# A change to a kernel

A Trainium2 kernel in Tile. Each change is traced through the code before it is run; then its result is given, and at the end why.

## The inputs

From the reference program:

~~~python
D_MODEL = 1024
BATCH = 1
SEQ = 256
DEPTH = 1
CHUNK = 64
N_MOD = 6
EPS = 1e-6
M_HEADS = 4
M_QK_DIM = 128
M_V_DIM = 256
M_QK_WIDTH = M_HEADS * M_QK_DIM
M_V_WIDTH = M_HEADS * M_V_DIM
CONV_WIDTH = 4
A_HEADS = 8
Q_LORA = 384
KV_LORA = 256
QK_NOPE = 128
QK_ROPE = 64
V_HEAD = 128
A_V_WIDTH = A_HEADS * V_HEAD
ROPE_THETA = 10000.0
Q_BLOCK = 128
N_BRANCHES = 2
IN_SIZES = (M_QK_WIDTH, M_QK_WIDTH, M_V_WIDTH, M_V_WIDTH, M_HEADS, M_HEADS,
            Q_LORA, KV_LORA, QK_ROPE, N_BRANCHES * D_MODEL)
D_IN = sum(IN_SIZES)
IN_SPLIT_POINTS = tuple(sum(IN_SIZES[:i + 1]) for i in range(len(IN_SIZES) - 1))
N_GROUPS = 4
EXPERTS_PER_GROUP = 8
N_EXPERTS = N_GROUPS * EXPERTS_PER_GROUP
TOP_K = 2
D_EXPERT = 256
MOE_BLOCK = 128
HEAD_DIM = 64
BLOCK_Q = 128
RMS_EPS = 1e-6
NEG_INF = -1e30
TINY = 1e-30
FOX_HEADS = 4
FORGET_BIAS_INIT = 3.0
DIL_WINDOWS = (128, 512, 2048)
DIL_RATES = (1, 4, 16)
DIL_HEADS_PER_GROUP = 2
NSA_HEADS = 6
NSA_KV_GROUPS = 2
NSA_SEL_TOPK = 8
def setup_inputs(seed=0):
    out = dict(first_inputs(seed))
    for name, value in second_inputs(seed + 1).items():
        if name != "x":
            out[name + "_2"] = value
    return out
def setup_inputs(seed=0):
    import zlib
    import numpy as np
    out = dict(_drawn_inputs(seed))
    spreads = {}
    factors = {'mod_b': 3.111,
     'norm1_g': 8.0,
     'conv_b': 8.0,
     'igate_b': 8.0,
     'fgate_b': 6.259,
     'q_norm_g': 8.0,
     'kv_norm_g': 8.0,
     'norm2_g': 5.02,
     'b_group': 8.0,
     'b_router': 8.0,
     'norm1_g_2': 6.038,
     'cmp_pe_2': 8.0,
     'norm2_g_2': 3.609,
     'conv_b_2': 5.184,
     'final_g_2': 2.786}
    for name, (base, spread) in spreads.items():
        noise = np.random.default_rng([zlib.crc32(name.encode()), seed]).standard_normal(out[name].shape)
        drawn = base * np.exp(spread * noise) if base else spread * noise
        out[name] = __import__('jax').numpy.asarray(drawn.astype(out[name].dtype))
    for name, factor in factors.items():
        out[name] = (out[name] * factor).astype(out[name].dtype)
    return out
~~~

## The kernel

This version passes the check below. Parts that the changes do not touch are left out, as marked.

~~~python
import numpy as np
from contextlib import ExitStack
import concourse.bass as bass
import concourse.tile as tile
from concourse import mybir
import concourse._compat as _compat
def _quiet(msg, *args, **kwargs):
    pass
_compat.warn_once_per_call_stack = _quiet
_compat.log.warn_once_per_call_stack = _quiet
F32 = mybir.dt.float32
F32R = mybir.dt.float32r
I32 = mybir.dt.int32
AF = mybir.ActivationFunctionType
OP = mybir.AluOpType
AX = mybir.AxisListType
PSUM = bass.MemoryType.PSUM
P = 128
T = 256
D = 1024
KD = D // P
EPS = 1e-6
BIG = -1e30
TINY = 1e-30
# ... lines 25 to 33 stand in the diff
PUMP0 = 2
PUMP1 = 1
PUMP = 1
LATE = 2
CAT = 4
SPLIT = 512
# ... lines 40 to 45 left out
def _cols(w, parts):
    return np.concatenate([w[:, a:b] for a, b in parts], axis=1)
def _tiles(w):
    K, N = w.shape
    return w.reshape(K // P, P, N // P, P).transpose(2, 1, 0, 3).reshape(N // P, P, K)
def _kblk(w, kb):
    K, N = w.shape
    return w.reshape(K // (P * kb), kb, P, N).transpose(0, 2, 1, 3).reshape(K // (P * kb), P, kb * N)
def _pad(w, n):
    return _kblk(np.concatenate([w, np.zeros((w.shape[0], n - w.shape[1]), w.dtype)], axis=1), KD)[0]
def _col(v):
    return v.reshape(-1, P).T
def _group(t, n):
    a, p, f = t.shape
    return t.reshape(a // n, n, p, f).transpose(0, 2, 1, 3).reshape(a // n, p, n * f)
COLS = {}
ROWS = {}
def _layout(parts, where):
    at = 0
# ... lines 65 to 68 left out
def tables():
# ... lines 70 to 101 left out
    for q, tt in enumerate((t0, t1)):
        out2.append((f"cval{q}", np.tile((ends <= tt).astype(f), (1, 6))))
    out2.append(("hsel", np.stack([(i // NCMP == h).astype(f) for h in range(6)], axis=1)))
    return tuple([(n, np.ascontiguousarray(a, dtype=f)) for n, a in o] for o in (first, out, tri, trig, out2))
def arrange(x, c, mod_w, mod_b, norm1_g, w_in, conv_w, conv_b, igate_b, fgate_b, q_norm_g, kv_norm_g,
# ... lines 107 to 112 left out
    at = dict(q=0, k=512, v=1024, o=2048, i=3072, f=3076, cq=3080, ckv=3464, kr=3720, g=3784)
    kr, kr1, kr2 = (at["kr"], at["kr"] + 64), (at["kr"], at["kr"] + 32), (at["kr"] + 32, at["kr"] + 64)
    p1 = _cols(w1, [(3080, 3464), (3464, 3720), kr, kr2, kr1, (0, 1024)])
    a = {}
    a["xT"] = x[0].reshape(T, KD, P).transpose(2, 1, 0).reshape(P, KD * T)
    half = np.concatenate([np.r_[512 * j:512 * j + 512, 1024 + 512 * j:1536 + 512 * j] for j in range(2)])
    a["mod0"] = mod_w[0][:, half].reshape(4, 2, P, 2, 1024).transpose(3, 0, 2, 1, 4).reshape(8, P, 2048)
    a["mod1"] = mod_w[0][:, 2048:4096].reshape(KD, P, 2048)
    a["mod2"] = mod_w[0][:, 4096:].reshape(4, 2, P, 2, 1024).transpose(3, 0, 2, 1, 4).reshape(8, P, 2048)
# ... lines 122 to 124 left out
    a["win_og"] = _group(_tiles(_cols(w1, [(2048, 3072), (3784, 5832)])), 2)
    uq = w_uq[0].reshape(384, 8, 192)
    rope = uq[:, :, 128:]
    a["uq"] = _group(_tiles(np.concatenate([
        uq[:, :, :128].reshape(384, 1024), rope.reshape(384, 512),
        np.concatenate([rope[:, :, 32:], rope[:, :, :32]], axis=2).reshape(384, 512)], axis=1)), 4)
    ukv = w_ukv[0].reshape(256, 8, 256)
    a["uk"] = _group(_tiles(ukv[:, :, :128].reshape(256, 1024)), 8)
    a["uv"] = _kblk(ukv[:, :, 128:].reshape(256, 1024), 2)
    bm, ba = _tiles(w_branch_m[0]), _tiles(w_branch_a[0])
# ... lines 135 to 142 stand in the diff
    acols = [(S["kc"], S["kc"] + 256), (S["qa"], S["qa"] + 512), (S["qb"], S["qb"] + 768)] + qc + [
        (S["ksl"], S["ksl"] + 128), (S["kwn"], S["kwn"] + 128), (S["g"], S["g"] + 3072)]
    tl = _tiles(_cols(w2, acols))
# ... lines 146 to 152 left out
    for n, w in (("ck1", cmp_k_w1_2), ("cv1", cmp_v_w1_2)):
        a[n] = w[0].reshape(2, 8, P, 256).transpose(0, 2, 1, 3).reshape(2, P, 2048)
    pc = w_pc_2[0].reshape(6, 64, D)
# ... lines 156 to 160 left out
    a["dn"] = _kblk(w_down_2[0], 2)
    sm = [("n2", _col(norm2_g[0])), ("cw", np.concatenate([_col(conv_w[0, j]) for j in range(4)], axis=1)),
          ("cb", _col(conv_b[0])), ("qg", _col(q_norm_g[0])), ("kvg", _col(kv_norm_g[0])),
          ("fg", _col(final_norm_g)), ("n12", _col(norm1_g_2[0])), ("n22", _col(norm2_g_2[0])), ("b2", _col(bcol2)),
          ("pe", cmp_pe_2[0].reshape(16, P).T),
# ... lines 166 to 186 left out
class Prog:
    def __init__(self, tc, I, O):
        self.tc, self.nc, self.I, self.O = tc, tc.nc, I, O
        self.where, self.rwhere = {}, {}
    def pool(self, es, name, bufs, side="left", space=None):
        kw = dict(name=name, bufs=bufs, reuse_waits="tile")
        if space is not None:
            kw["space"] = space
        else:
            kw["side"] = side
        return es.enter_context(self.tc.tile_pool(**kw))
# ... lines 198 to 200 left out
    def co(self, name, a=0, n=None):
        at, w = COLS[name]
        return self.where[name][:, at + a:at + a + (w - a if n is None else n)]
    def ro(self, name, a=0, n=None):
        at, w = ROWS[name]
        return self.rwhere[name][:, at + a:at + a + (w - a if n is None else n)]
# ... lines 207 to 212 left out
    def rows(self, pool, name, names, queue=None):
        n = self.I[name].shape[1]
        t = pool.tile([P, n], F32, name=name, tag=name)
# ... lines 216 to 235 stand in the diff
        hi = self.spl.tile([P, SPLIT], F32R, name="whi", tag="whi")[:, :F]
        lo = self.spl.tile([P, SPLIT], F32R, name="wlo", tag="wlo")[:, :F]
        nc.scalar.copy(hi, src)
        nc.vector.tensor_tensor(out=lo, in0=src, in1=hi.bitcast(F32), op=OP.subtract)
        return hi, lo
    def tile_a(self, src, act, outs):
        K = src.shape[-1] // P
        ah, al = act
        mm = self.nc.tensor.matmul
        where = {k: (out, k == k0, k == k1 - 1) for out, k0, k1 in outs for k in range(k0, k1)}
        for h0 in range(0, K, SPLIT // P):
            ks = range(h0, min(K, h0 + SPLIT // P))
            hi, lo = self.split(src[:, h0 * P:(ks[-1] + 1) * P])
            for k in ks:
                out, first, last = where[k]
                s = slice((k - h0) * P, (k - h0 + 1) * P)
                mm(out, hi[:, s], ah[:, k], start=first, stop=False)
                mm(out, hi[:, s], al[:, k], start=False, stop=False)
            for k in ks:
                out, first, last = where[k]
                s = slice((k - h0) * P, (k - h0 + 1) * P)
                mm(out, lo[:, s], ah[:, k], start=False, stop=last)
    def tile_b(self, src, N, act, k0, outs, first, last):
        mm = self.nc.tensor.matmul
        ah, al = act
        kb = src.shape[-1] // N
        step = max(1, SPLIT // N)
        for j in range(0, kb, step):
            n = min(step, kb - j)
            hi, lo = self.split(src[:, j * N:(j + n) * N])
# ... lines 266 to 283 left out
        for _ in range(3):
# ... lines 285 to 288 left out
    def sumsq1(self, ps, src, i, n, tmp, scale=1.0):
# ... lines 290 to 292 left out
        nc.scalar.activation(sq, src, AF.Square, scale=scale)
        j = 32 * (i % nt)
        nc.tensor.matmul(ps[j:j + 32, :T], self.co("ones", 0, 32), sq, start=i < nt, stop=i >= n - nt)
    def sumsq(self, ps, src, ks, tmp, scale=None):
# ... lines 297 to 299 left out
    def sumcol(self, ps, parts, col, tmp):
        nc = self.nc
        sb = []
        for part, nt, n in parts:
            sb.append(tmp.tile([P, T], F32, name="sqs", tag="x", bufs=5))
            nc.scalar.copy(sb[-1][:32 * nt], part[:32 * nt, :T])
        for i, (part, nt, n) in enumerate(parts):
# ... lines 307 to 309 left out
        for i, (part, nt, n) in enumerate(parts):
            s = slice(2 * i, 2 * i + 2)
            nc.vector.tensor_scalar(out=col[:, s], in0=ps[:, s], scalar1=float(n * EPS), scalar2=None, op0=OP.add)
    def few(self, src, w, width, n, psum, tmp):
        nc = self.nc
        nt = P // width
        part = psum("m", 1)
# ... lines 317 to 328 left out
            self.nc.tensor.matmul(ps[:, q * P:(q + 1) * P], col[:, q:q + 1].to_broadcast([P, P]), self.co("ident"),
                                  start=True, stop=True)
    def norm(self, out, src, ks, tmp, psum):
        part = psum("m", 1)
# ... lines 333 to 340 left out
        mm = self.nc.tensor.matmul
# ... lines 342 to 361 left out
    def turn(self, Pn, ps, out):
        nc = self.nc
        for j in range(3):
            s = slice(j * P, (j + 1) * P)
            nc.tensor.transpose(ps[:, s], Pn[:, s], self.co("ident"))
        nc.scalar.copy(out, ps[:, 0:384])
    def pv(self, out, v0, v1, PT, first=True, last=True):
        mm = self.nc.tensor.matmul
        mm(out[:, 0:256], v0, PT[:, 0:256], start=first, stop=False)
        mm(out[:, 128:256], v1, PT[:, 256:384], start=False, stop=last)
    def run(self, stop=None):
        tc, nc, I = self.tc, self.nc, self.I
        v, a, g, te = nc.vector, nc.scalar, nc.gpsimd, nc.tensor
        es = ExitStack()
        with es:
            keep = self.pool(es, "keep", 1)
            xT = keep.tile([P, KD, T], F32, name="xT")
            self.const(keep, "first", ["c", "modb", "n1"], nc.sync)
            nc.sync.dma_start(xT, I["xT"].rearrange("p (k t) -> p k t", k=KD))
# ... lines 381 to 389 stand in the diff
                self.dump("x1", xT)
# ... lines 391 to 397 stand in the diff
            self.block2()
    def mod(self, t0, W, src, psum, pool, load=None):
# ... lines 400 to 402 left out
        for ch in range(KD // kb):
            w = (load or self.load)(src(ch))
# ... lines 405 to 412 left out
    def modcols(self, ps, t0, W, psum, pool):
        nc = self.nc
        row = pool.tile([P, 512], F32, name="mrow", tag="yf", bufs=1)
        nc.scalar.copy(row[:, :W], ps[:, :W])
        nq = W // P
        tmp = psum("md", 1)
        for q in range(nq):
            nc.tensor.transpose(tmp[:, q * P:(q + 1) * P], row[:, q * P:(q + 1) * P], self.co("ident"))
# ... lines 421 to 424 left out
    def pump(self, n=1):
        while n and self.later:
            try:
                next(self.later[0])
                n -= 1
            except StopIteration:
                self.later.pop(0)
    def mixer(self, em):
        tc, nc, I = self.tc, self.nc, self.I
        v, a, g, te = nc.vector, nc.scalar, nc.gpsimd, nc.tensor
        mm = te.matmul
        xT, modc, cols = self.xT, self.modc, self.cols
        with ExitStack() as eo:
# ... lines 438 to 440 left out
            pb = self.pool(em2, "pb", 1, "right")
            ps = self.pool(eo, "ps1", 1, space=PSUM)
            def psum(tag, bufs):
                return ps.tile([P, 512], F32, name="ps_" + tag, tag=tag, bufs=bufs)
# ... lines 445 to 448 left out
            with ExitStack() as ei:
                pa = self.pool(ei, "pa", 1)
                tm = self.pool(ei, "tm", 2)
                hf, vaT, om, conv = [pa.tile([P, KD, T], F32, name=n) for n in ("hf", "va", "om", "conv")]
# ... lines 453 to 462 left out
                ac = cols[:, 0:8]
# ... lines 464 to 496 left out
                parts = [psum("s", 2) for _ in range(2)]
                groups = ((0, 3, "qg"), (3, 2, "kvg"))
                cn = act("cn")
                def win_a(ch):
# ... lines 501 to 512 left out
                    for j in range(2):
# ... lines 514 to 530 left out
                        else:
# ... lines 532 to 540 left out
                            th = tm.tile([P, T], F32, name="th", tag="x", bufs=5)
# ... lines 542 to 616 left out
                for hd in range(8):
# ... lines 618 to 624 left out
                    PT = tm.tile([P, 384], F32, name="PT", tag="PT")
# ... lines 626 to 653 left out
                cm = self.co("cmask").unsqueeze(1).to_broadcast([P, 2, P])
# ... lines 655 to 670 left out
                for ch in range(4):
                    w = self.load(I["win_og"][ch])
                    pp = psum("a", 2)
                    for j in range(2):
                        self.pump(PUMP)
                        self.tile_a(w[:, j * 1024:(j + 1) * 1024], h, [(pp[:, j * T:(j + 1) * T], 0, KD)])
                    a.activation(om[:, 2 * ch:2 * ch + 2], pp.rearrange("p (j t) -> p j t", j=2), AF.Tanh, scale=0.5)
                ym = act("ym")
                for hd in range(4):
                    self.pump(PUMP)
# ... lines 681 to 684 left out
                    for q, s in enumerate((slice(0, 128), slice(128, 384))):
# ... lines 686 to 690 left out
                    for q, s in enumerate((slice(0, 128), slice(128, 384))):
                        v.tensor_scalar(out=Pn[:, s], in0=Pn[:, s], scalar1=c[:, q:q + 1], scalar2=0.5, op0=OP.mult, op1=OP.mult)
                    PT = tm.tile([P, 384], F32, name="PT", tag="PT")
                    self.turn(Pn, psum("t", 1), PT)
                    yp = psum("y", 1)
                    for m in range(2):
                        hs = slice(hd * 256 + m * P, hd * 256 + (m + 1) * P)
                        self.pv(yp[:, m * T:(m + 1) * T], vm[:, 0, hs], vm[:, 1, hs], PT)
                    yf = tm.tile([P, 2, T], F32, name="yf", tag="yf", bufs=1)
# ... lines 700 to 715 stand in the diff
                w = self.load(I["br"][n])
                pp = psum("a", 2)
                self.tile_a(w[:, :1024], ym, [(pp[:, :T], 0, KD)])
                self.tile_a(w[:, 1024:], ya, [(pp[:, T:], 0, KD)])
                m1 = t2.tile([P, T], F32, name="m1", tag="m1")
                m2 = t2.tile([P, T], F32, name="m2", tag="m2")
                v.scalar_tensor_tensor(out=m1, in0=gates[:, n], scalar=1.0, in1=pp[:, :T], op0=OP.add, op1=OP.mult)
                v.scalar_tensor_tensor(out=m2, in0=gates[:, 8 + n], scalar=1.0, in1=pp[:, T:], op0=OP.add, op1=OP.mult)
                v.tensor_tensor(out=m1, in0=m1, in1=m2, op=OP.add)
                self.hilo(m1, mg[0][:, n], mg[1][:, n])
            g1 = cols[:, 16:24]
# ... lines 727 to 733 stand in the diff
            v.scalar_tensor_tensor(out=ac, in0=modc[:, 32:40], scalar=1.0, in1=self.co("n2"), op0=OP.add, op1=OP.mult)
            v.tensor_scalar(out=ac, in0=ac, scalar1=float(D ** 0.5), scalar2=None, op0=OP.mult)
            part, lpart = psum("m", 1), psum("md", 1)
            for ch in range(4):
                pp = psum("a", 2)
                for j in range(2):
                    n = 2 * ch + j
                    o = pp[:, j * T:(j + 1) * T]
                    self.tile_a(wo[ch][:, j * 1024:(j + 1) * 1024], mg, [(o, 0, KD)])
                    v.scalar_tensor_tensor(out=xT[:, n], in0=o, scalar=g1[:, n:n + 1], in1=xT[:, n], op0=OP.mult, op1=OP.add)
                    self.sumsq1(part, xT[:, n], n, KD, t2)
                    xa = t2.tile([P, T + 1], F32, name="xa", tag="xa")
                    v.tensor_scalar(out=xa[:, :T], in0=xT[:, n], scalar1=ac[:, n:n + 1], scalar2=None, op0=OP.mult)
# ... lines 747 to 752 stand in the diff
            v.tensor_copy(lsb, lpart[:, :T + 1])
            self.rsqrt(c[:, 2:4], c[:, 0:2], c[:, 4:6], c[:, 6:8])
            self.rs2 = c[:, 2:4]
# ... lines 756 to 766 left out
    def logsig(self, z, e):
        nc = self.nc
        nc.scalar.activation(e, z, AF.Abs)
        nc.scalar.activation(e, e, AF.Exp, scale=-1.0)
        nc.scalar.activation(e, e, AF.Ln, bias=1.0)
        nc.vector.scalar_tensor_tensor(out=z, in0=z, scalar=0.0, in1=e, op0=OP.min, op1=OP.subtract)
    def moe(self):
        tc, nc, I = self.tc, self.nc, self.I
        v, a, g, te = nc.vector, nc.scalar, nc.gpsimd, nc.tensor
        mm = te.matmul
        xT, modc, cols = self.xT, self.modc, self.cols
        with ExitStack() as eo:
            pm = self.pool(eo, "pm", 1, "right")
            tm = self.pool(eo, "tm2", 2, "right")
            ps = self.pool(eo, "ps2", 1, space=PSUM)
            def psum(tag, bufs):
                return ps.tile([P, 512], F32, name="ps_" + tag, tag=tag, bufs=bufs)
            ac, rsc, L = cols[:, 24:32], self.rs2, self.L
# ... lines 785 to 793 left out
            def col(name, w=NE):
                return pm.tile([P, 2, w], F32, name=name)
# ... lines 796 to 814 left out
            top(oh[:, 0], p1, NE, sc, 2)
            v.scalar_tensor_tensor(out=p2, in0=oh[:, 0], scalar=4.0 * BIG, in1=p1, op0=OP.mult, op1=OP.add)
            top(oh[:, 1], p2, NE, sc, 4)
# ... lines 818 to 822 left out
                mm(pp[:, 32:64], self.co("ones"), oh[:, i, 0], start=i == 0, stop=False)
                mm(pp[:, 32:64], self.co("ustrict"), oh[:, i, 1], start=False, stop=i == 1)
# ... lines 825 to 855 stand in the diff
                v.tensor_tensor(out=out, in0=out, in1=u, op=OP.mult)
            def weigh():
# ... lines 858 to 869 left out
                    v.tensor_scalar(out=W[:, q], in0=oh[:, 0, q], scalar1=wa[:, q, 0:1], scalar2=None, op0=OP.mult)
                    v.scalar_tensor_tensor(out=W[:, q], in0=oh[:, 1, q], scalar=wa[:, q, 1:2], in1=W[:, q], op0=OP.mult, op1=OP.add)
# ... lines 872 to 878 stand in the diff
                for q in range(2):
                    mm(pp[:, 0:NE], self.co("ones"), M[:, q], start=q == 0, stop=q == 1)
                v.tensor_copy(thr, pp[:, 0:NE])
                v.tensor_reduce(out=cm[:, 0:1], in_=thr, axis=AX.X, op=OP.max)
                v.scalar_tensor_tensor(out=eh, in0=thr, scalar=cm[:, 0:1], in1=self.co("riota", 0, NE), op0=OP.is_ge, op1=OP.mult)
                v.tensor_reduce(out=cm[:, 1:2], in_=eh, axis=AX.X, op=OP.max)
                v.tensor_scalar(out=eh, in0=eh, scalar1=cm[:, 1:2], scalar2=None, op0=OP.is_equal)
                v.tensor_scalar(out=cm[:, 1:2], in0=cm[:, 1:2], scalar1=-1.0, scalar2=float(NE), op0=OP.mult, op1=OP.add)
# ... lines 887 to 893 stand in the diff
                    v.tensor_reduce(out=ps2[:, :, i], in_=pr[:, i], axis=AX.X, op=OP.add)
            g2 = modc[:, 40:48]
            xgs = [pm.tile([P, 4, P], F32, name=f"xg{i}") for i in range(2)]
            Phs = {}
            def places(b):
                Phs[b] = []
                for q in range(2):
                    ph = tm.tile([P, P], F32, name=f"Ph{q}", tag=f"Ph{q}")
                    v.tensor_tensor(out=ph.rearrange("p (e c) -> p e c", e=4),
                                    in0=pos[:, q, 4 * b:4 * b + 4].unsqueeze(2).to_broadcast([P, 4, CAP]),
                                    in1=self.co("iota", 0, CAP).unsqueeze(1).to_broadcast([P, 4, CAP]), op=OP.is_equal)
                    Phs[b].append(ph)
            def gather(b):
                for hf in range(2):
                    o = psum("x", 2)
                    for i in range(4):
                        d = hf * 4 + i
                        for q in range(2):
                            mm(o[:, i * P:(i + 1) * P], hn[:, q, d * P:(d + 1) * P], Phs[b][q], start=q == 0, stop=q == 1)
                    for i in range(4):
                        d = hf * 4 + i
                        if hf:
                            v.tensor_scalar(out=xgs[hf][:, i], in0=o[:, i * P:(i + 1) * P], scalar1=ac[:, d:d + 1],
                                            scalar2=modc[:, 24 + d:25 + d], op0=OP.mult, op1=OP.add)
                        else:
                            a.activation(xgs[hf][:, i], o[:, i * P:(i + 1) * P], AF.Identity, scale=ac[:, d:d + 1],
# ... lines 920 to 933 stand in the diff
            def turned(b, ga):
                o = psum("x", 2)
                for k in range(2):
                    te.transpose(o[:, k * P:(k + 1) * P], ga[:, k * P:(k + 1) * P], self.co("ident"))
                aT = tm.tile([P, 2, P], F32, name="aT", tag="aT", bufs=1)
                a.copy(aT, o[:, 0:256].rearrange("p (k s) -> p k s", k=2))
                PT = tm.tile([P, T], F32, name="PT", tag="PT", bufs=1)
                o = psum("x", 2)
                for q in range(2):
                    ph = Phs[b][q]
                    v.tensor_tensor(out=ph.rearrange("p (e c) -> p e c", e=4), in0=ph.rearrange("p (e c) -> p e c", e=4),
                                    in1=W[:, q, 4 * b:4 * b + 4].unsqueeze(2).to_broadcast([P, 4, CAP]), op=OP.mult)
# ... lines 946 to 975 stand in the diff
                                    op0=OP.add, op1=OP.is_equal)
                o = psum("x", 2)
                for d in range(KD):
                    for q in range(2):
                        mm(o[:, d * CAP:(d + 1) * CAP], hn[:, q, d * P:(d + 1) * P], po[:, q], start=q == 0, stop=q == 1)
                xs = pm.tile([P, KD, CAP], F32, name="xs")
                for d in range(KD):
                    a.activation(xs[:, d], o[:, d * CAP:(d + 1) * CAP], AF.Identity, scale=ac[:, d:d + 1],
                                 bias=modc[:, 24 + d:25 + d])
                gu = psum("gu", 2)
                for d in range(KD):
                    mm(gu[:CAP], xs[:, d], w[d // 4][:, d % 4 * 512:(d % 4 + 1) * 512], start=d == 0, stop=d == KD - 1)
                ga = tm.tile([P, 256], F32, name="ga", tag="ga")[:CAP]
                act(ga, gu[:CAP, 0:256], gu[:CAP, 256:512])
                o = psum("x", 2)
                for k in range(2):
                    te.transpose(o[:, k * CAP:(k + 1) * CAP], ga[:, k * P:(k + 1) * P], self.co("ident")[:CAP, :CAP])
                aT = tm.tile([P, 2, P], F32, name="aT", tag="aT", bufs=1)[:, :, :CAP]
                a.copy(aT, o[:, 0:2 * CAP].rearrange("p (k s) -> p k s", k=2))
                PT = tm.tile([P, T], F32, name="PT", tag="PT", bufs=1)[:CAP]
                o = psum("x", 2)
                for q in range(2):
# ... lines 998 to 1009 stand in the diff
            spare()
            for b in range(NB):
                ga = gateup(b)
                if b + 1 < NB:
# ... lines 1014 to 1031 stand in the diff
        mm = te.matmul
        xT, g2 = self.xT, self.modc[:, 40:48]
        with tc.If(most > CAP, preferred_fallthrough_block=False):
# ... lines 1035 to 1076 stand in the diff
        mm = te.matmul
        xT, cols = self.xT, self.cols
        with ExitStack() as eo:
            self.spl = self.pool(eo, "spl2", SPL2, "right")
            pc = self.pool(eo, "pc", 1)
            self.pc = pc
            pact = self.pool(eo, "pact", 2, "right")
# ... lines 1084 to 1089 left out
            self.ffn(eo)
    def scaled(self, h, x, k, c):
        self.nc.scalar.activation(h[0][:, k], x[:, k], AF.Copy, scale=c[:, k:k + 1])
        self.nc.vector.scalar_tensor_tensor(out=h[1][:, k], in0=x[:, k], scalar=c[:, k:k + 1], in1=h[0][:, k].bitcast(F32),
                                            op0=OP.mult, op1=OP.subtract)
    def attend(self, ei):
        tc, nc, I = self.tc, self.nc, self.I
        v, a, g, te = nc.vector, nc.scalar, nc.gpsimd, nc.tensor
        mm = te.matmul
        xT, cols = self.xT, self.cols
        pa = self.pool(ei, "pa2", 1, "right")
        tm = self.pool(ei, "tm3", 2, "right")
        sm = self.pool(ei, "sm3", 4, "right")
        ps = self.pool(ei, "ps3", 1, space=PSUM)
        def psum(tag, bufs):
            return ps.tile([P, 512], F32, name="ps_" + tag, tag=tag, bufs=bufs)
# ... lines 1106 to 1113 left out
        parts = [psum("s", 2) for _ in range(2)]
# ... lines 1115 to 1183 left out
        for ch in range(1, EARLY):
            pps.append(prods(ch, h0))
        for ch, pp in enumerate(pps):
# ... lines 1187 to 1192 left out
        hf = pa.tile([P, 24, T], F32, name="hf2", tag="gt")
# ... lines 1194 to 1197 left out
        for ch in range(EARLY, 8):
# ... lines 1199 to 1213 left out
        gates = pa.tile([P, 24, T], F32, name="gates2", tag="gt")
# ... lines 1215 to 1228 left out
        for kv in range(2):
            F = tm.tile([P, 16, 2, NCMP], F32, name="F", tag="big6", bufs=1)
# ... lines 1231 to 1236 left out
            part = psum("a", 3)
# ... lines 1238 to 1278 left out
        cm = self.co("cmask").unsqueeze(1).to_broadcast([P, 2, P])
# ... lines 1280 to 1289 left out
        def finish(Pn, yo, vs):
            PT = tm.tile([P, 384], F32, name="PT", tag="PT")
# ... lines 1292 to 1306 left out
        for p in range(2):
            Pd = tm.tile([P, 3, 384], F32, name="Pd", tag="big6", bufs=1)
            for gi in range(3):
                S = psum("s", 2)
                self.scores(S, [(q_[:, 2 + gi], kz[:, 2 + gi, p])])
                at = COLS[f"dil{gi}0"][0]
# ... lines 1313 to 1332 left out
        for i in range(3):
            yp = psum("y", 2)
            for gi in range(2):
# ... lines 1336 to 1350 left out
                for b in range(2):
                    self.softmax(Pn[b], Pn[b], sm, gc[:, :, hd * 3 + 1 + b])
                    PT = tm.tile([P, 384], F32, name="PT", tag="PT")
# ... lines 1354 to 1384 left out
        for ch in range(11, 21 - LATE):
# ... lines 1386 to 1390 left out
        for ch in range(4):
# ... lines 1392 to 1396 left out
            m6 = tm.tile([P, 3, 2, T], F32, name="mm", tag="big6", bufs=1)
# ... lines 1398 to 1407 left out
        part = psum("s", 2)
        for ch in range(4):
# ... lines 1410 to 1419 left out
    def ffn(self, eo):
        tc, nc, I = self.tc, self.nc, self.I
        v, a, g, te = nc.vector, nc.scalar, nc.gpsimd, nc.tensor
        mm = te.matmul
        xT, cols = self.xT, self.cols
        pf = self.pool(eo, "pf", 1, "right")
        tm = self.pool(eo, "tm4", 2, "right")
        ps = self.pool(eo, "ps4", 1, space=PSUM)
        def psum(tag, bufs):
            return ps.tile([P, 512], F32, name="ps_" + tag, tag=tag, bufs=bufs)
# ... lines 1430 to 1441 left out
        def up(k, pp, r=None):
# ... lines 1443 to 1471 left out
        for k in range(KD):
            hf = tm.tile([P, T], F32, name="hf", tag="x", bufs=5)
# ... lines 1474 to 1476 left out
        def rows(q, j):
# ... lines 1478 to 1484 left out
        for k2 in range(KF // 2):
# ... lines 1486 to 1491 left out
            em = ExitStack()
# ... lines 1493 to 1495 left out
            for i, nh in steps:
                k = 2 * k2 + i
                ah, al = acts[k]
                hi, lo = self.split(w[:, i * 1024 + nh * 512:i * 1024 + nh * 512 + 512])
# ... lines 1500 to 1507 left out
        for nh in range(2):
# ... lines 1509 to 1517 left out
        for nh in range(2):
# ... lines 1519 to 1530 left out
    arrays, I = {}, {}
    for name, v in packed.items():
        arrays[f"in_{name}_dram"] = v
        I[name] = nc.dram_tensor(f"in_{name}_dram", v.shape, mybir.dt.from_np(v.dtype), kind="ExternalInput").ap()
# ... lines 1535 to 1539 left out
~~~

## The check

Each version is built for the chip and then run in the instruction-level simulator with its race detector on. The run must end, and the outputs must be finite and agree with the reference within bounds. A version can fail by a data race, a semaphore race, a deadlock, NaN or inf, wrong values, a read of memory that it has not written, or a refusal by the build. The simulator fills memory that was never written with NaN and refuses most reads of bytes that still belong to an earlier tile. Tile gives a tile its slot at its first write; tiles of one tag take their slots in the order in which the code first writes them, while other ready work may be reordered; a deadlock over slots is found when the kernel is built.

## Change 1, to the kernel above

~~~diff
--- before.py
+++ after.py
@@ -25,9 +25,9 @@
 NE = 32
 CAP = 32
 RING1 = 6
-RING2 = 6
-RING3 = 6
-RING4 = 5
+RING2 = 9
+RING3 = 5
+RING4 = 3
 EARLY = 5
 EARLY2 = 3
 SPL2 = 7
@@ -135,8 +135,8 @@
     a["br"] = np.concatenate([bm, ba], axis=2)
     a["wo"] = _group(_tiles(w_out[0]), 2)
     gu = np.concatenate([w_expert_gate[0], w_expert_up[0]], axis=2)
-    a["egu"] = gu.reshape(NE, 2, 4, P, 512).transpose(0, 1, 3, 2, 4).reshape(NE * 2, P, 2048)
-    a["edn"] = w_expert_down[0].reshape(NE, 2, P, D).transpose(0, 2, 1, 3).reshape(NE, P, 2048)
+    a["egu"] = gu.reshape(NE // 4, 4, KD, P, 512).transpose(0, 2, 3, 1, 4).reshape(NE // 4, KD, P, 2048)
+    a["edn"] = (w_expert_down[0].reshape(NE // 4, 4, 2, P, 2, 512).transpose(0, 4, 2, 3, 1, 5).reshape(NE // 4, 4, P, 2048))
     S = dict(qa=0, ka=256, va=512, fa=768, qb=772, kb=1156, vb=1540, qc=1924, kc=2308, vc=2436, ksl=2564,
              vsl=2692, kwn=2820, vwn=2948, gc=3076, g=3094)
     qc = [(S["qc"] + 64 * h, S["qc"] + 64 * h + 64) for h in (0, 3, 1, 4, 2, 5)]
@@ -216,20 +216,30 @@
         (queue or self.nc.scalar).dma_start(t, self.I[name].to_broadcast([P, n]))
         for k in names:
             self.rwhere[k] = t
-    def add_slots(self, es, name, n, after=0):
-        k = self.loads % len(self.slots) if self.slots else 0
-        old = self.slots[k:] + self.slots[:k]
-        self.slots = old[:after] + [self.pool(es, name, n)] * n + old[after:]
-        self.loads = 0
     def slot(self):
-        w = self.slots[self.loads % len(self.slots)].tile([P, 2048], F32, name="w", tag="w")
-        self.loads += 1
-        return w
+        return self.ring.tile([P, 2048], F32, name="w", tag="w")
     def load(self, src):
         w = self.slot()
         F = src.shape[-1]
         self.nc.sync.dma_start(w[:, :F], src)
         return w[:, :F]
+    def add_eslots(self, es, name, n):
+        self.eslots += [self.pool(es, name, n)] * n
+    def eslot(self):
+        w = self.eslots[self.eloads % len(self.eslots)].tile([P, 2048], F32, name="w", tag="w")
+        self.eloads += 1
+        return w
+    def issue(self, n=99):
+        while n and self.order and len(self.ahead) < len(self.eslots):
+            w = self.eslot()
+            for at, src in self.order.pop(0):
+                self.nc.sync.dma_start(at(w), src)
+            self.ahead.append(w)
+            n -= 1
+    def weights(self):
+        return self.ahead.pop(0)
+    def chunks(self, b):
+        return [[(lambda w: w, self.I[n][b, i])] for n, k in (("egu", KD), ("edn", 4)) for i in range(k)]
     def split(self, src):
         nc = self.nc
         F = src.shape[-1]
@@ -381,9 +391,9 @@
             self.const(keep, "tab0", ["ident", "ones", "sel32"], nc.sync)
             modc = keep.tile([P, 48], F32, name="modc")
             cols = keep.tile([P, 64], F32, name="cols")
-            self.slots, self.loads = [], 0
-            self.add_slots(es, "ring", RING1)
-            ring1 = self.slots
+            self.ring = self.pool(es, "ring", RING1)
+            self.eslots, self.eloads, self.ahead = [], 0, []
+            self.order = [x for b in range(NE // 4 - 1) for x in self.chunks(b)]
             self.xT, self.modc, self.cols, self.keep = xT, modc, cols, keep
             with ExitStack() as em:
                 self.mixer(em)
@@ -391,7 +401,6 @@
                 if stop == 1:
                     return
                 self.moe()
-            self.slots, self.loads = ring1, 0
             self.dump("x2", xT)
             if stop == 2:
                 return
@@ -700,16 +709,17 @@
                     v.scalar_tensor_tensor(out=yf, in0=om[:, 2 * hd:2 * hd + 2], scalar=1.0,
                                            in1=yp.rearrange("p (j t) -> p j t", j=2), op0=OP.add, op1=OP.mult)
                     self.hilo(yf, ym[0][:, 2 * hd:2 * hd + 2], ym[1][:, 2 * hd:2 * hd + 2])
-                gates = pb.tile([P, 16, T], F32, name="gates", tag="gt")
-                for ch in range(8):
-                    w = self.load(I["win_og"][4 + ch])
-                    pp = psum("a", 2)
-                    for j in range(2):
-                        self.pump(PUMP)
-                        self.tile_a(w[:, j * 1024:(j + 1) * 1024], h, [(pp[:, j * T:(j + 1) * T], 0, KD)])
-                    a.activation(gates[:, 2 * ch:2 * ch + 2], pp.rearrange("p (j t) -> p j t", j=2), AF.Tanh, scale=0.5)
                 self.pump(99)
-            self.add_slots(em, "ring2", RING2)
+            gates = pb.tile([P, 16, T], F32, name="gates", tag="gt")
+            self.add_eslots(em, "ring2", RING2)
+            for ch in range(8):
+                w = self.load(I["win_og"][4 + ch])
+                if ch == 3:
+                    self.issue(RING2)
+                pp = psum("a", 2)
+                for j in range(2):
+                    self.tile_a(w[:, j * 1024:(j + 1) * 1024], h, [(pp[:, j * T:(j + 1) * T], 0, KD)])
+                a.activation(gates[:, 2 * ch:2 * ch + 2], pp.rearrange("p (j t) -> p j t", j=2), AF.Tanh, scale=0.5)
             t2 = self.pool(em2, "t2", 2, "right")
             mg = act("mg", pb0, 1)
             for n in range(8):
@@ -727,7 +737,9 @@
             v.tensor_scalar(out=g1, in0=modc[:, 16:24], scalar1=0.5, scalar2=None, op0=OP.mult)
             em2.close()
             wo = [self.load(I["wo"][ch]) for ch in range(4)]
-            self.add_slots(em, "ring3", RING3)
+            self.add_eslots(em, "ring3", RING3)
+            self.eslots += [self.ring] * RING1
+            self.issue(RING3 + RING1 - 4)
             t2 = self.pool(eo, "t3", 2, "right")
             self.const(t2, "wr", ["wr"], nc.sync)
             ac = cols[:, 24:32]
@@ -747,6 +759,7 @@
                     g.tensor_copy(xa[:, T:], modc[:, 24 + n:25 + n])
                     r = 64 * (n % 2)
                     mm(lpart[r:r + 64, :T + 1], self.co("wr", n * 64, 64), xa, start=n < 2, stop=n >= KD - 2)
+                self.issue(1)
             c = self.keep.tile([P, 8], F32, name="c2")
             self.sumcol(psum("m", 1), [(part, 4, D)], c[:, 0:2], t2)
             lsb = t2.tile([P, T + 1], F32, name="lsb", tag="xa")
@@ -825,31 +838,9 @@
             v.scalar_tensor_tensor(out=pos, in0=pp[:, 0:64].rearrange("p (q e) -> p q e", q=2), scalar=1.0, in1=M,
                                    op0=OP.add, op1=OP.mult)
             self.dump("pos", pos)
-            self.add_slots(eo, "ring4", RING4, len(self.slots))
-            egu = I["egu"].rearrange("(e h) p f -> e h p f", h=2)
+            self.add_eslots(eo, "ring4", RING4)
+            self.issue()
             NB = NE // 4
-            def chunks(b):
-                return ([egu[e, hf] for hf in range(2) for e in range(4 * b, 4 * b + 4)] +
-                        [I["edn"][e] for e in range(4 * b, 4 * b + 4)])
-            order = []
-            for b in range(NB - 1):
-                order += chunks(b)
-            order[:4] = [[egu[e + i, 0][:, 1024 * r:1024 * r + 1024] for i in range(2)] for r in range(2) for e in (0, 2)]
-            ahead = []
-            def issue():
-                while order and len(ahead) < len(self.slots):
-                    src = order.pop(0)
-                    if isinstance(src, list):
-                        ahead.append(self.slot())
-                        for i in range(2):
-                            nc.sync.dma_start(ahead[-1][:, 1024 * i:1024 * i + 1024], src[i])
-                    else:
-                        ahead.append(self.load(src))
-            issue()
-            def weights(n):
-                w = ahead[:n]
-                del ahead[:n]
-                return w
             def act(out, gt, u):
                 a.activation(out, gt, AF.Tanh, scale=0.5)
                 v.scalar_tensor_tensor(out=out, in0=out, scalar=1.0, in1=gt, op0=OP.add, op1=OP.mult)
@@ -872,7 +863,7 @@
             thr = pm.tile([P, NE], F32, name="thr")
             eh = pm.tile([P, NE], F32, name="eh")
             cm = pm.tile([P, 4], F32, name="cm")
-            ci = pm.tile([P, 2], I32, name="ci")
+            ci = pm.tile([P, 3], I32, name="ci")
             ps2 = col("ps2", 2)
             def spare():
                 pp = psum("c", 2)
@@ -887,7 +878,9 @@
                 v.scalar_tensor_tensor(out=thr, in0=eh, scalar=float(-CAP), in1=thr, op0=OP.mult, op1=OP.add)
                 v.tensor_reduce(out=cm[:, 2:3], in_=thr, axis=AX.X, op=OP.max)
                 v.tensor_scalar(out=thr, in0=eh, scalar1=float(CAP), scalar2=float(CAP), op0=OP.mult, op1=OP.add)
-                v.tensor_copy(ci, cm[:, 1:3])
+                v.tensor_copy(ci[:, 0:2], cm[:, 1:3])
+                v.tensor_scalar(out=ci[:, 2:3], in0=ci[:, 0:1], scalar1=3, scalar2=None, op0=OP.bitwise_and)
+                v.tensor_scalar(out=ci[:, 0:1], in0=ci[:, 0:1], scalar1=2, scalar2=None, op0=OP.logical_shift_right)
                 for i, x in enumerate((pos, W)):
                     for q in range(2):
                         v.tensor_tensor(out=pr[:, i, q], in0=x[:, q], in1=eh, op=OP.mult)
@@ -920,14 +913,11 @@
                                          bias=modc[:, 24 + d:25 + d])
             def gateup(b):
                 gu = psum("gu", 2)
-                for hf in range(2):
-                    w = weights(4)
-                    for i in range(4):
-                        d = hf * 4 + i
-                        for j in range(4):
-                            wj, at = (w[i // 2 * 2 + j // 2], j % 2 * 2 + i % 2) if d < 4 and not b else (w[j], i)
-                            mm(gu[32 * j:32 * j + 32], xgs[hf][:, i, j * CAP:(j + 1) * CAP], wj[:, at * 512:(at + 1) * 512],
-                               start=d == 0, stop=d == KD - 1)
+                for d in range(KD):
+                    w = self.weights()
+                    for j in range(4):
+                        mm(gu[32 * j:32 * j + 32], xgs[d // 4][:, d % 4, j * CAP:(j + 1) * CAP], w[:, j * 512:(j + 1) * 512],
+                           start=d == 0, stop=d == KD - 1)
                 ga = tm.tile([P, 256], F32, name="ga", tag="ga")
                 act(ga, gu[:, 0:256], gu[:, 256:512])
                 return ga
@@ -946,30 +936,27 @@
                     te.transpose(o[:, q * P:(q + 1) * P], ph, self.co("ident"))
                 a.copy(PT, o[:, :T])
                 return aT, PT
-            def scatter(dn, PT, rows):
+            def scatter(dn, nh, PT, rows):
+                eo_ = tm.tile([P, 512], F32, name="eo", tag="eo")[:rows]
+                a.copy(eo_, dn[:rows])
+                for d0 in range(0, 4, 2):
+                    o = psum("c", 2)
+                    for i in range(2):
+                        d = nh * 4 + d0 + i
+                        mm(o[:, i * T:(i + 1) * T], eo_[:, (d0 + i) * P:(d0 + i + 1) * P], PT, start=True, stop=True)
+                        v.scalar_tensor_tensor(out=xT[:, d], in0=o[:, i * T:(i + 1) * T], scalar=g2[:, d:d + 1], in1=xT[:, d],
+                                               op0=OP.mult, op1=OP.add)
+            def down(aT, PT):
                 for nh in range(2):
-                    eo_ = tm.tile([P, 512], F32, name="eo", tag="eo")[:rows]
-                    a.copy(eo_, dn[nh][:rows])
-                    for d0 in range(0, 4, 2):
-                        o = psum("c", 2)
-                        for i in range(2):
-                            d = nh * 4 + d0 + i
-                            mm(o[:, i * T:(i + 1) * T], eo_[:, (d0 + i) * P:(d0 + i + 1) * P], PT, start=True, stop=True)
-                            v.scalar_tensor_tensor(out=xT[:, d], in0=o[:, i * T:(i + 1) * T], scalar=g2[:, d:d + 1], in1=xT[:, d],
-                                                   op0=OP.mult, op1=OP.add)
-            def down(b, aT, PT):
-                w = weights(4)
-                dn = [psum("dn", 2) for _ in range(2)]
-                for js in ((0, 1), (2,), (3,)) if b == NB - 1 else (range(4),):
-                    for nh in range(2):
-                        for k in range(2):
-                            for j in js:
-                                r = slice(j * CAP, (j + 1) * CAP)
-                                mm(dn[nh][r], aT[:, k, r], w[j][:, k * 1024 + nh * 512:k * 1024 + nh * 512 + 512],
-                                   start=k == 0, stop=k == 1)
-                scatter(dn, PT, P)
+                    dn = psum("dn", 2)
+                    for k in range(2):
+                        w = self.weights()
+                        for j in range(4):
+                            r = slice(j * CAP, (j + 1) * CAP)
+                            mm(dn[r], aT[:, k, r], w[:, j * 512:(j + 1) * 512], start=k == 0, stop=k == 1)
+                    scatter(dn, nh, PT, P)
             def extra():
-                w = weights(3)
+                w = [self.weights() for _ in range(3)]
                 po = pm.tile([P, 2, CAP], F32, name="po")
                 for q in range(2):
                     v.tensor_scalar(out=po[:, q], in0=self.co("iota", 0, CAP), scalar1=float(CAP), scalar2=ps2[:, q, 0:1],
@@ -998,12 +985,11 @@
                     v.tensor_scalar(out=po[:, q], in0=po[:, q], scalar1=ps2[:, q, 1:2], scalar2=None, op0=OP.mult)
                     te.transpose(o[:CAP, q * P:(q + 1) * P], po[:, q], self.co("ident"))
                 a.copy(PT, o[:CAP, :T])
-                dn = [psum("dn", 2) for _ in range(2)]
                 for nh in range(2):
+                    dn = psum("dn", 2)
                     for k in range(2):
-                        mm(dn[nh][:CAP], aT[:, k], w[2][:, k * 1024 + nh * 512:k * 1024 + nh * 512 + 512],
-                           start=k == 0, stop=k == 1)
-                scatter(dn, PT, CAP)
+                        mm(dn[:CAP], aT[:, k], w[2][:, (nh * 2 + k) * 512:(nh * 2 + k + 1) * 512], start=k == 0, stop=k == 1)
+                    scatter(dn, nh, PT, CAP)
             places(0)
             gather(0)
             weigh()
@@ -1014,18 +1000,24 @@
                     places(b + 1)
                     gather(b + 1)
                 aT, PT = turned(b, ga)
-                down(b, aT, PT)
-                issue()
+                down(aT, PT)
+                self.issue()
                 if b == NB - 3:
-                    e = nc.values_load(ci[0:1, 0:1], engines=(mybir.EngineType.SP,), min_val=0, max_val=NE - 1)
-                    order += [egu[bass.ds(e, 1), hf].rearrange("o p f -> (o p) f") for hf in range(2)]
-                    order += [I["edn"][bass.ds(e, 1)].rearrange("o p f -> (o p) f")]
-                    order += chunks(NB - 1)
-                    issue()
+                    eb, ej = [nc.values_load(ci[0:1, i:i + 1], engines=(mybir.EngineType.SP,), min_val=0, max_val=hi)
+                              for i, hi in ((0, NB - 1), (2, 3))]
+                    def four(w):
+                        return w.rearrange("p (i f) -> p i f", i=4)
+                    self.order += [[(four, self.expert(n, eb, ej, i0))] for n, i0 in (("egu", 0), ("egu", 4), ("edn", 0))]
+                    self.order += self.chunks(NB - 1)
+                    self.issue()
                 if b == NB - 2:
                     extra()
-                    issue()
+                    self.issue()
                     self.overflow(tm, pm, psum, hn, W, pos, thr, nc.values_load(ci[0:1, 1:2], min_val=0, max_val=T))
+    def expert(self, name, b, j, i0):
+        x = self.I[name].rearrange("b i p (j f) -> b j i p f", j=4)
+        j = slice(j, j + 1) if isinstance(j, int) else bass.ds(j, 1)
+        return x[bass.ds(b, 1), j, i0:i0 + 4].rearrange("o q i p f -> p (o q i) f")
     def overflow(self, tm, pm, psum, hn, W, pos, thr, most):
         tc, nc, I = self.tc, self.nc, self.I
         v, a, te = nc.vector, nc.scalar, nc.tensor
@@ -1035,42 +1027,49 @@
             Wo = pm.tile([P, 2, NE], F32, name="Wo")
             v.tensor_tensor(out=Wo, in0=pos, in1=thr.unsqueeze(1).to_broadcast([P, 2, NE]), op=OP.is_gt)
             v.tensor_tensor(out=Wo, in0=Wo, in1=W, op=OP.mult)
-            hT = self.slot().rearrange("p (k t) -> p k t", k=KD)
+            Wo = Wo.rearrange("p q (b j) -> p q j b", j=4)
+            hT = self.eslot().rearrange("p (k t) -> p k t", k=KD)
             for d in range(KD):
                 o = psum("x", 2)
                 for q in range(2):
                     te.transpose(o[:, q * P:(q + 1) * P], hn[:, q, d * P:(d + 1) * P], self.co("ident"))
                 a.activation(hT[:, d], o[:, :T], AF.Identity, scale=self.cols[:, 24 + d:25 + d], bias=self.modc[:, 24 + d:25 + d])
-            egu = I["egu"].rearrange("(e h) p f -> e h p f", h=2)
-            with tc.For_i(0, NE, 1) as e:
-                def part(src):
-                    return self.load(src.rearrange("o p f -> (o p) f"))
-                gu = [psum("gu", 2) for _ in range(2)]
-                for hf in range(2):
-                    w = part(egu[bass.ds(e, 1), hf])
+            parts = [self.eslot() for _ in range(6)]
+            with tc.For_i(0, NE // 4, 1) as b:
+                for j in range(4):
+                    def part(name, i0):
+                        w = parts.pop(0)
+                        parts.append(w)
+                        nc.sync.dma_start(w.rearrange("p (i f) -> p i f", i=4), self.expert(name, b, j, i0))
+                        return w
+                    gu = [psum("gu", 2) for _ in range(2)]
+                    for hf in range(2):
+                        w = part("egu", 4 * hf)
+                        for q in range(2):
+                            for dd in range(4):
+                                d = 4 * hf + dd
+                                mm(gu[q], hT[:, d, q * P:(q + 1) * P], w[:, dd * 512:(dd + 1) * 512], start=d == 0, stop=d == KD - 1)
+                    aT = [tm.tile([P, 2, P], F32, name=n, tag=n, bufs=1) for n in ("aT", "PT")]
                     for q in range(2):
-                        for dd in range(4):
-                            d = 4 * hf + dd
-                            mm(gu[q], hT[:, d, q * P:(q + 1) * P], w[:, dd * 512:(dd + 1) * 512], start=d == 0, stop=d == KD - 1)
-                aT = [tm.tile([P, 2, P], F32, name=n, tag=n, bufs=1) for n in ("aT", "PT")]
-                for q in range(2):
-                    th = tm.tile([P, 512], F32, name="th", tag="eo")[:, 0:256]
-                    ac = tm.tile([P, 256], F32, name="ga", tag="ga")
-                    a.activation(th, gu[q][:, 0:256], AF.Tanh, scale=0.5)
-                    v.scalar_tensor_tensor(out=ac, in0=th, scalar=1.0, in1=gu[q][:, 0:256], op0=OP.add, op1=OP.mult)
-                    v.scalar_tensor_tensor(out=ac, in0=ac, scalar=Wo[:, q, bass.ds(e, 1)], in1=gu[q][:, 256:512], op0=OP.mult, op1=OP.mult)
-                    o = psum("x", 2)
-                    for k in range(2):
-                        te.transpose(o[:, k * P:(k + 1) * P], ac[:, k * P:(k + 1) * P], self.co("ident"))
-                    a.copy(aT[q], o[:, 0:256].rearrange("p (k s) -> p k s", k=2))
-                wd = part(I["edn"][bass.ds(e, 1)])
-                for q in range(2):
-                    for d in range(KD):
-                        o = psum("c", 2)
+                        th = tm.tile([P, 512], F32, name="th", tag="eo")[:, 0:256]
+                        ac = tm.tile([P, 256], F32, name="ga", tag="ga")
+                        a.activation(th, gu[q][:, 0:256], AF.Tanh, scale=0.5)
+                        v.scalar_tensor_tensor(out=ac, in0=th, scalar=1.0, in1=gu[q][:, 0:256], op0=OP.add, op1=OP.mult)
+                        v.scalar_tensor_tensor(out=ac, in0=ac, scalar=Wo[:, q, j, bass.ds(b, 1)], in1=gu[q][:, 256:512],
+                                               op0=OP.mult, op1=OP.mult)
+                        o = psum("x", 2)
                         for k in range(2):
-                            mm(o[:, :P], wd[:, k * D + d * P:k * D + (d + 1) * P], aT[q][:, k], start=k == 0, stop=k == 1)
-                        v.scalar_tensor_tensor(out=xT[:, d, q * P:(q + 1) * P], in0=o[:, :P], scalar=g2[:, d:d + 1],
-                                               in1=xT[:, d, q * P:(q + 1) * P], op0=OP.mult, op1=OP.add)
+                            te.transpose(o[:, k * P:(k + 1) * P], ac[:, k * P:(k + 1) * P], self.co("ident"))
+                        a.copy(aT[q], o[:, 0:256].rearrange("p (k s) -> p k s", k=2))
+                    wd = part("edn", 0)
+                    for q in range(2):
+                        for d in range(KD):
+                            o = psum("c", 2)
+                            for k in range(2):
+                                at = (d // 4 * 2 + k) * 512 + d % 4 * P
+                                mm(o[:, :P], wd[:, at:at + P], aT[q][:, k], start=k == 0, stop=k == 1)
+                            v.scalar_tensor_tensor(out=xT[:, d, q * P:(q + 1) * P], in0=o[:, :P], scalar=g2[:, d:d + 1],
+                                                   in1=xT[:, d, q * P:(q + 1) * P], op0=OP.mult, op1=OP.add)
     def block2(self):
         tc, nc, I = self.tc, self.nc, self.I
         v, a, g, te = nc.vector, nc.scalar, nc.gpsimd, nc.tensor
~~~

### Trace

1. Hunks, in order.
- Constants: RING2 6→9, RING3 6→5, RING4 5→3.
- Packing: `egu` becomes (8, 8, 128, 2048), `edn` (8, 4, 128, 2048); each chunk holds four experts side by side.
- Loader: `slot` draws only from `self.ring`; new `eslots`, `eloads`, `ahead`, `issue`, `weights`, `chunks`.
- `run`: `order` is built at the start; the reset to `ring1` is gone.
- Mixer: the gates loop leaves `ei`, its pumps are dropped, `ring2` opens before it and `issue(RING2)` runs at `ch == 3`.
- After `em2.close()`: `ring3` opens, six ring slots join `eslots`, 7 issues; one more per `wo` chunk.
- MoE: `ring4`, `ci` gets 3 columns, new `gateup`/`down`/`scatter`/`extra`, the `expert` view, and a rewritten overflow loop.

2. Space. Rings total 6+9+5+3 = 23 tiles of 8 KiB, as 6+6+6+5 = 23 did, so the final peak in the MoE is unchanged. While only `ring2` is open the rings grow by 24 KiB (15 tiles against 12), and with `ring3` by 16 KiB (20 against 18). `ring2` opens after `ei` has closed `pa` and `tm`; `pa` alone holds `hf`, `va`, `om`, `conv`, 32 KiB. `ring3` opens after `em2.close()` has given back `pb`. Parts of the other pools are in left-out lines, so no total can be formed; this stays a residual risk.

3. Names that outlive `ei`. The gates loop now runs after `ei` closes and reads `h`. Does `h` live in `pa`? Its allocation is left out. `ym` is made by `act("ym")` inside `ei` and is read in the `br` loop outside, so the default pool of `act` outlives `ei`; that suggests the same for `h`, without proving it. `gates` is in `pb`, `psum` is from `eo`, and `self.split` is already used in the `br` loop. None of `hf`, `om`, `tm` is read in the moved lines.

4. Pump. 16 `self.pump(PUMP)` calls are gone. `self.pump(99)` still follows the heads and runs until `self.later` is empty or 99 yields; mod work has at most 8 chunks per generator, so it is expected to end there, before `g1` reads `modc[:, 16:24]`.

5. Slot sequence. At `ch == 3`: `len(eslots)` = 9, loads 0–8 go to `ring2`, `ahead` = 9. Next, `eslots` is 9+5+6 = 20, and `issue(5+6-4)` = 7 takes loads 9–13 into `ring3` and 14, 15 into `ring`. Four `self.issue(1)` calls take 16–19 into `ring`, making `ahead` 20. With `ring4`, length 23, `eloads` = 20 maps to index 20, and `issue()` takes 20–22. Each growth occurs when `eloads` equals the old length or lies below it unwrapped, so the modulo never jumps.

6. Could the shared `ring` deadlock? Its six slots hold four `wo` tiles plus loads 14 and 15, which replace the last `br` tiles. Load 16 needs a slot from `wo[0]`, and its `self.issue(1)` stands after both `tile_a` calls on that chunk. Sync-queue loads behind it are not needed to finish `wo[0]`: the `wr` constant, needed by `lpart`, is issued after load 15 but before load 16. Loads 14 and 15 wait on `br` work, which needs none of these. No cycle. At `ch == 3`, the nine `ring2` DMAs wait for their slots at most on work of `ei`, already written ahead of them; the `win_og` loads queued behind are needed only by the later gates.

7. Steady state. `order` holds 7·12 = 84 chunks. A trip takes 8 in `gateup` and 4 in `down`, 12 in all, so `ahead` goes 23→11→23. Issued totals: 35 after b=0, 83 after b=4. At b=5 consumed is 72, the last chunk is issued (84), `ahead` = 12. Then 3 expert loads and 12 of block 7 are appended; `issue` takes 11, filling 23. b=6 consumes to 84, leaving 11; the remaining 4 make 15. `extra()` takes exactly the 3 dynamic tiles, leaving 12 for b=7. Order agrees with consumption.

8. Overflow slots. `eloads` is 99, 99 % 23 = 7. `hT` takes index 7 and `parts` indices 8–13; live tiles are loads 87–98, indices 18–22 and 0–6. Seven distinct free slots, so neither an overwrite nor a wait on block 7. Inside the loop 4·3 = 12 loads rotate over six tiles, each used twice; Tile's semaphores order the reuse in an iteration, and the back edge is a barrier. First write of `parts` occurs in the loop at fixed tiles, and each read follows its DMA.

9. Layout. `egu` is [b, d, p, j, f]: `w[:, j*512:(j+1)*512]` is expert 4b+j at row block d, matching `xgs[d // 4][:, d % 4, ...]`. `edn` transpose (0,4,2,3,1,5) gives chunk nh·2+k; `down` pops nh outer, k inner. `expert` picks column block j and four chunks into `p (i f)`: `extra` reads d%4 of tile d//4, and (nh·2+k)·512 of `w[2]`; overflow's `at` is the same. Shapes are [128, 4, 512] on both sides. The grouping `(o q i)` merges two size-1 dims with i; both have count 1, so no address is lost.

10. Expert index. `cm[:, 1:2]` becomes an index in 0..31, copied to integer `ci`. `bitwise_and` with 3 fills column 2 before column 0 is shifted right by 2. Is the immediate legal? The Trainium skill states that in raw-bit mode (VectorE scalar operands page) an immediate is a raw 32-bit pattern and logical operations are exact; the operand is int32 and the constants Python ints. Bounds 7 and 3 fit. The count that `tc.If` compares with `CAP` remains `ci[0:1, 1:2]`. `Wo` viewed as `p q j b` steps 4 elements in b, giving weight 4b+j.

11. PSUM. `gu` and `dn` write four 32-partition quadrants of one bank with `start` at d=0 or k=0 for each. The Trainium skill's PSUM page says `first_mm` clears one bank over the quadrants written, so one j does not clear another. `dn` is now taken once per nh with tag "dn", bufs 2; each is copied by `a.copy(eo_, dn[:rows])`. The bank count is unchanged, and `scatter` with CAP rows contracts `eo_[:32]` with `PT[:32]`.

12. Weighing. No printed line produces a fault. The riskiest new access is the reuse of `ring` slots by expert chunks while `wo` is live; step 6 finds no cycle there. Remaining doubt lies in unseen space, the home of `h`, and the build of the doubly dynamic view. The forecast is a pass.

Verdict before the run: it passes the check (chance of passing: 75 in 100).

### Result

The version passed the check.

## Why change 1 passed

A near version deadlocked:

~~~text
DeadlockException: Deadlock detected!
Tile w_5401 (needed by I-5134, BassTileConditionalBlock from kernel.py::1026) is waiting for a slot of tag 'w' (without tag= or offset=, a tile's tag is its name) of pool 'ring' (bufs=6); only 2 of that tag's slots are held (by w_4891, w_4893), but this control-flow block can't start until as many are free as its body uses.
If the tiles on a line above must be live at the same time, raise bufs= for their tag or give some of them another tag.
  line 1533, in kernel: with tile.TileContext(nc, schedule_with_timeline_sim=True) as tc:
~~~

From that version to this one:

~~~diff
--- before.py
+++ after.py
@@ -1035,8 +1035,10 @@
                     te.transpose(o[:, q * P:(q + 1) * P], hn[:, q, d * P:(d + 1) * P], self.co("ident"))
                 a.activation(hT[:, d], o[:, :T], AF.Identity, scale=self.cols[:, 24 + d:25 + d], bias=self.modc[:, 24 + d:25 + d])
+            parts = [self.eslot() for _ in range(6)]
             with tc.For_i(0, NE // 4, 1) as b:
                 for j in range(4):
                     def part(name, i0):
-                        w = self.eslot()
+                        w = parts.pop(0)
+                        parts.append(w)
                         nc.sync.dma_start(w.rearrange("p (i f) -> p i f", i=4), self.expert(name, b, j, i0))
                         return w
~~~

The riskiest place is the `tc.If` block in `overflow`. `eslots` holds nine `ring2` entries (0–8), five `ring3` (9–13), six `ring` (14–19) and three `ring4` (20–22). After `extra()`, loads 87–98 still wait in `ahead` for the last block, at indices 18–22 and 0–6; 87 and 88 sit in `ring`. They are consumed only by `gateup` and `down` after the block.

The near version called `self.eslot()` in `part`, so the body, four `j` times three parts, took twelve tiles at indices 8–19, six of them from `ring`. The message states the rule: the block "can't start until as many are free as its body uses". `ring` has six slots, two held by w_4891 and w_4893, likely loads 87 and 88. Only four were free, and the two holders wait for code behind the block.

`parts = [self.eslot() for _ in range(6)]` stops the walk at indices 8–13: one `ring2` tile, five `ring3`, none from `ring`. `ring2` then fits exactly: seven ahead, `hT` at 7, one part at 8. `parts.pop(0)` with `parts.append(w)` uses each of the six tiles twice per loop trip.

On a chip. No chip run of this version is shown, and a pass in the simulator leaves that open.

The trace in hindsight. The forecast was right. Step 8 decided it: `hT` at index 7 and `parts` at 8–13 stay clear of the twelve live loads, and the recount agrees. It did not state the rule that a block starts only when the slots its body has yet to take are free, which comes from the message; step 12 put the greatest risk at `wo` instead. The pass settles the open doubts in the checker: space (step 2), the home of `h` (step 3) and the doubly dynamic view (steps 9 and 12). Steps 2 and 3 rested on left-out allocations, and step 4 guessed at the length of the generators.

To carry over. When tiles from shared rings are first written inside a conditional block, and prefetched tiles that only code after the block consumes hold slots of such a ring, count per tag of each pool the distinct tiles the whole body uses, and add those prefetched tiles; the sum must fit `bufs`.
